# A change to a kernel

A Trainium2 kernel in raw Bass. Each change is traced through the code before it is run; then its result is given, and at the end why.

## The inputs

From the reference program:

~~~python
D_MODEL = 1024
BATCH = 1
SEQ = 128
DEPTH = 1
DEC_BATCH = 1
DEC_SEQ = 512
PAST_LEN = 128
GRID_W = 64
HG_HEADS = 4
HG_DK = 128
HG_DV = 128
HG_CHUNK = 64
DA_HEADS = 4
DA_DQK = 64
DA_DV = 2 * DA_DQK
Q_BLOCK = 128
N_EXPERTS = 16
EC_CAPACITY = 2
D_FF_EXPERT = 1024
ROPE_BASE = 10000.0
EPS = 1e-6
HG_W = HG_HEADS * HG_DK
HG_WV = HG_HEADS * HG_DV
DA_WQK = DA_HEADS * 2 * DA_DQK
DA_WV = DA_HEADS * DA_DV
SPLIT_SIZES = (HG_W, HG_W, HG_W, HG_WV, HG_WV, DA_WQK, DA_WQK, DA_WV, 2 * D_MODEL)
N_IN = sum(SPLIT_SIZES)
kernel_name = 'hybrid_hgrn2_diffattn_ec_moe_diffusion_step'
_drawn_inputs = setup_inputs
def setup_inputs(seed: int = 0) -> dict:
    key = jax.random.key(seed)
    ks = jax.random.split(key, 26)
    def nrm(k, shape, s):
        return jax.random.normal(k, shape, jnp.float32) * s
    D = D_MODEL
    return {
        'x_prompt': nrm(ks[0], (BATCH, SEQ, D), 1.0),
        'x_sample': nrm(ks[1], (DEC_BATCH, DEC_SEQ, D), 1.0),
        'cache_k': nrm(ks[2], (DEC_BATCH, DEPTH, PAST_LEN, DA_HEADS, 2, DA_DQK), 1.0),
        'cache_v': nrm(ks[3], (DEC_BATCH, DEPTH, PAST_LEN, DA_HEADS, DA_DV), 1.0),
        'state_hgrn': nrm(ks[4], (DEC_BATCH, DEPTH, 2, HG_HEADS, HG_DK, HG_DV), 0.5),
        'c': nrm(ks[5], (DEC_BATCH, D), 1.0),
        'c_ctx': nrm(ks[6], (D,), 1.0),
        'norm1_w': 1.0 + nrm(ks[7], (DEPTH, D), 0.02),
        'norm2_w': 1.0 + nrm(ks[8], (DEPTH, D), 0.02),
        'w_mod': nrm(ks[9], (DEPTH, D, 6 * D), 0.5 * D ** -0.5),
        'b_mod': nrm(ks[10], (DEPTH, 6 * D), 0.02),
        'w_in': nrm(ks[11], (DEPTH, D, N_IN), D ** -0.5),
        'b_gate': nrm(ks[12], (DEPTH, 2 * D), 0.02),
        'hgrn_lb_logits': nrm(ks[13], (2, DEPTH + 1, HG_W), 0.1),
        'hgrn_norm_w': 1.0 + nrm(ks[14], (DEPTH, HG_HEADS, HG_DV), 0.02),
        'qk_norm_w': 1.0 + nrm(ks[15], (DEPTH, 2, DA_DQK), 0.02),
        'diff_lambda': nrm(ks[16], (DEPTH, 4, DA_DQK), 0.1),
        'diff_subln_w': 1.0 + nrm(ks[17], (DEPTH, DA_DV), 0.02),
        'w_branch_hgrn': nrm(ks[18], (DEPTH, HG_WV, D), HG_WV ** -0.5),
        'w_branch_attn': nrm(ks[19], (DEPTH, DA_WV, D), DA_WV ** -0.5),
        'w_out': nrm(ks[20], (DEPTH, D, D), D ** -0.5),
        'router_w': nrm(ks[21], (DEPTH, D, N_EXPERTS), D ** -0.5),
        'w_exp_gate': nrm(ks[22], (DEPTH, N_EXPERTS, D, D_FF_EXPERT), D ** -0.5),
        'w_exp_up': nrm(ks[23], (DEPTH, N_EXPERTS, D, D_FF_EXPERT), D ** -0.5),
        'w_exp_down': nrm(ks[24], (DEPTH, N_EXPERTS, D_FF_EXPERT, D), D_FF_EXPERT ** -0.5),
    }
def setup_inputs(seed=0):
    import zlib
    import numpy as np
    out = dict(_drawn_inputs(seed))
    spreads = {}
    factors = {'cache_k': 3.467,
     'cache_v': 2.863,
     'state_hgrn': 8.0,
     'norm1_w': 3.01,
     'norm2_w': 8.0,
     'b_gate': 8.0,
     'hgrn_norm_w': 8.0,
     'qk_norm_w': 2.776,
     'diff_lambda': 7.664,
     'diff_subln_w': 25.076}
    for name, (base, spread) in spreads.items():
        noise = np.random.default_rng([zlib.crc32(name.encode()), seed]).standard_normal(out[name].shape)
        drawn = base * np.exp(spread * noise) if base else spread * noise
        out[name] = jnp.asarray(drawn.astype(out[name].dtype))
    for name, factor in factors.items():
        out[name] = (out[name] * factor).astype(out[name].dtype)
    return out
~~~

## The kernel

This version passes the check below. Parts that the changes do not touch are left out, as marked.

~~~python
from contextlib import ExitStack
import concourse.bass as bass
from concourse import mybir
F32 = mybir.dt.float32
F32R = mybir.dt.float32r
U32 = mybir.dt.uint32
U8 = mybir.dt.uint8
I32 = mybir.dt.int32
ALU = mybir.AluOpType
ACT = mybir.ActivationFunctionType
AX_X = mybir.AxisListType.X
P = 128
# ... lines 13 to 15 left out
T = NCTX + NLAT
NT = T // P
H = 4
# ... lines 19 to 28 left out
K_ID, K_MASK, K_RESET, K_SEL, K_COS, K_SIN = 0, 128, 128 + 14 * 64, 1664, 2048, 2304
# ... lines 30 to 32 left out
def fused_step(nc, A, outs):
# ... lines 34 to 39 left out
    with ExitStack() as ctx:
        def sem(name):
            return ctx.enter_context(nc.semaphore(name))
        N_ARENA = 30680
        arena = ctx.enter_context(nc.sbuf_tensor("arena", [P, N_ARENA], F32))[:, :]
        top = [0]
        def take(n):
            a = arena[:, top[0]:top[0] + n]
# ... lines 48 to 52 left out
        o_x = top[0]
# ... lines 54 to 57 left out
        sg = sg_flat.rearrange("p (h i n) -> p h i n", h=H, i=NT)
        oh = sg_flat.rearrange("p (h t) -> p h t", h=H)
        oa = take(2560).rearrange("p (h t) -> p h t", h=H)
        mg = arena[:, o_vso + 2560:o_vso + 7680].rearrange("p (c t) -> p c t", c=8)
        const = take(K_N - 14 * 64 + M8)
        o_st = top[0] - 512
# ... lines 64 to 72 left out
        reset = late(K_RESET, T)
# ... lines 74 to 95 left out
        modc = take(96).rearrange("p (q c) -> p q c", c=2)
# ... lines 97 to 100 left out
        ones = arena[:, top[0]:top[0] + P]
        ssq, rsq = take(80).rearrange("p (n e) -> p n e", e=8), take(80).rearrange("p (n e) -> p n e", e=8)
        negh = take(8)
        mx = take(2)
        nm, zz = [take(2) for _ in range(2)], [take(2) for _ in range(2)]
        rz = [take(2) for _ in range(3)]
        mix = take(1)
        sso, rso = take(1), take(1)
        ss5, rs5 = take(5), take(5)
        rmx, rzz, rrz = take(5), take(5), take(5)
        o_mrow = top[0]
        mrow = take(512)
        gst = [take(320) for _ in range(2)]
        state0 = arena[:, o_st:o_st + 1024].rearrange("p (d h e) -> p d h e", d=2, h=H)
        def part(base, n):
            return X[:, base:base + n]
        xnT = part(0, 5120).rearrange("p (k t) -> p k t", k=KD)
# ... lines 118 to 124 stand in the diff
        cv = part(8192, 512)
        ckT = part(8704, 512).rearrange("p (h t) -> p h t", h=H)
        pm = [[part(9216, 640), part(9856, 640)], [part(10496, 640), part(11904, 640)]]
        ATs = part(11136, 640)
        onb = part(11776, 128)
        lamv = part(7680, 256).rearrange("p (r e) -> p r e", r=4)
        lamp = part(7936, 128).rearrange("p (r e) -> p r e", r=2)
        sqq = part(9216, 512)
        qn = part(9728, 512)
        zr = part(10752, 512)
        QB = part(11264, 1280).rearrange("p (d t) -> p d t", d=2)
        sqo = part(8064, 128)
        Fb = part(0, 1280).rearrange("p (d t) -> p d t", d=2)
        Kb = part(1280, 1280).rearrange("p (d t) -> p d t", d=2)
        qh = part(2560, 640)
        bb = part(3200, 1280).rearrange("p (d t) -> p d t", d=2)
# ... lines 141 to 148 left out
        og = [Fb[:, 1, :]] * (H - 1) + [part(10624, 640)]
# ... lines 150 to 159 left out
        G1 = arena[:, o_vso:o_vso + 2048].rearrange("p (c n) -> p c n", c=2)
        m0 = o_vso + 2560
        vals = arena[:, m0 + 128:m0 + 208]
        idxf = arena[:, m0 + 208:m0 + 288]
        idxu = arena[:, m0 + 288:m0 + 368].bitcast(U32)
        gT = arena[:, m0 + 368:m0 + 384]
        iT = arena[:, m0 + 384:m0 + 400].bitcast(U32)
        gcur = arena[:, m0 + 400:m0 + 402]
        icur = arena[:, m0 + 402:m0 + 404].bitcast(U32)
        iscat = arena[:, m0 + 404:m0 + 405].bitcast(U32)
        iscatc = arena[:, m0 + 405:m0 + 406].bitcast(U32)
        iS = arena[:, m0 + 408:m0 + 424].bitcast(U32)
        iC = arena[:, m0 + 424:m0 + 440].bitcast(U32)
        A2f = arena[:, m0 + 512:m0 + 1152].rearrange("p (k t) -> p k t", k=KD)
        B2f = arena[:, m0 + 1152:m0 + 1792].rearrange("p (k t) -> p k t", k=KD)
        G2 = arena[:, m0 + 1792:m0 + 2816]
        xg = arena[:, m0 + 2816:m0 + 3840]
        aa = arena[:, m0 + 3840:m0 + 4864]
# ... lines 178 to 193 left out
        brow = arena[:, o_vso + 2048:o_vso + 2560]
        yq = [v_hg, arena[:, o_vso + 2560:o_vso + 5120].rearrange("p (i n) -> p i n", i=NT)]
# ... lines 196 to 204 left out
        def bank(b):
            return PS[:, 512 * b:512 * b + 512]
# ... lines 207 to 215 left out
        def use(key, pr, units=2, beside=0):
# ... lines 217 to 220 left out
        def piece(key, srcs, split=True):
# ... lines 222 to 227 left out
        def mod_piece(j, s):
            piece(("mod", j, s), [(0, 512, 4, rows(w_mod, 512 * j, 512, 4 * s, 4))], split=False)
        def mod_pieces(j):
            for s in range(2):
                mod_piece(j, s)
        ITER = [(h, i) for h in range(H) for i in range(NT)]
        NI = len(ITER)
        STEPS = []
        FIRST = (0, 2, 1, 3)
        piece(("mod", 0, 0), [(1024, 512, 2, rows(w_mod, 0, 512, 2, 2))], split=False)
        mod_piece(0, 1)
        for j in FIRST[1:]:
            mod_pieces(j)
            if j == 2:
                piece(("tok", 0, 0), [(0, 512, 4, rows(w_in, TOK[0], 512, 0, 4))])
        STEPS += [("mod", 0), ("xT", 0), ("hi", ("tok", 0, 0)), ("mod", 2), ("xT", 1), ("modc", 0), ("xT", 2), ("modc", 2),
                  ("lo", ("tok", 0, 0)),
                  ("mod", 1), ("xT", 3), ("xT", 4), ("hf", 0), ("mod", 3), ("modc", 1), ("modc", 3), ("hf", 1)]
        def gl_piece(c):
            piece(("gl", c), [(0, 256, 8, rows(w_in, C_GL + 256 * c, 256, 0, 8))])
        def head_pieces(h):
            piece(("f", h), [(0, 128, 8, rows(w_in, C_FF + 128 * h, 128, 0, 8)), (1024, 128, 8, rows(w_in, C_FB + 128 * h, 128, 0, 8))])
            piece(("q", h), [(0, 128, 8, rows(w_in, C_HQ + 128 * h, 128, 0, 8))])
        def br_piece(b, n):
            w = A[("w_branch_hgrn", "w_branch_attn")[b]][0]
            piece(("br", b, n), [(0, 512, 4, rows(w, 512 * n, 512, 0, 4))])
        def out_piece(n, s):
# ... lines 255 to 278 stand in the diff
        br_piece(1, 1)
        br_piece(0, 1)
        out_piece(0, 0)
        mod_piece(5, 0)
        out_piece(0, 1)
        mod_piece(5, 1)
        out_piece(1, 0)
        out_piece(1, 1)
        order = [k for k, _, sp in PIECES if sp]
        split(*order[1])
        for n in range(10):
            g, s = n // 2, n % 2
            split(*order[n + 2])
# ... lines 292 to 300 stand in the diff
            STEPS.append(("glv", k // 2, k % 2))
        at_da = {2: ("gl", 2), 4: ("gl", 3), 8: ("gl", 4), 12: ("f", 0), 16: ("q", 0), 19: ("gl", 5)}
        at_half = {n: n + 1 for n in range(-1, 19)} | {20: 20, 21: 21}
        for n in range(-1, NI + 2):
            STEPS.append(("da", n))
            if n - 1 in at_da:
                STEPS.append(("lo", at_da[n - 1]))
            if n in at_da:
                STEPS.append(("hi", at_da[n]))
            if n in at_half:
                half(at_half[n], 3)
                drain(at_half[n])
            if n == 19:
                STEPS.append(("pf", 0, 0, 0))
        def projections(h):
            return [("pf", h, 0, 0), ("pf", h, 0, 1), ("pf", h, 1, 0), ("pf", h, 1, 1), ("pq", h, 0), ("pq", h, 1)]
        STEPS += projections(0)[1:2] + [("f", 0, 0)] + projections(0)[2:4] + [("f", 0, 1)] + projections(0)[4:6]
        STEPS.append(("kb", 0))
        split("f", 1)
        STEPS += [("q", 0), ("qs", 0)]
        half(22, 2)
# ... lines 322 to 328 stand in the diff
            for lv in range(LEVELS):
                STEPS.append(("lev", h, lv))
                if (h, lv) in LEVEL_SPLITS:
                    split(*LEVEL_SPLITS[h, lv])
                if lv == 2 and h:
                    STEPS.append(("oTe", h - 1))
                if todo:
                    STEPS.append(todo.pop(0))
# ... lines 337 to 354 stand in the diff
                    drain(28 + lv // 2)
                if h == H - 1 and lv in (0, 2, 4):
# ... lines 357 to 364 stand in the diff
            STEPS.append(("prep2", h))
            if h + 1 < H:
# ... lines 367 to 374 stand in the diff
            if h + 1 < H:
                STEPS.append(("qs", h + 1))
                k = (25, 27, 28)[h]
                half(k, 3)
                drain(k)
            else:
                STEPS.append(("lo", ("br", 1, 0)))
                STEPS += [("ol", kt) for kt in range(4, 8)]
                STEPS.append(("hi", ("br", 0, 0)))
# ... lines 384 to 391 stand in the diff
        STEPS += [("ol", kt) for kt in range(4)]
        LATE = [4, 5, 10, 11]
        for c in range(8):
            if c >= 2:
                STEPS.append(("my", c))
            if c == 3:
                split("br", 0, 1)
            STEPS.append(("mrg", c))
            if c in (1, 4):
                split(*{1: ("br", 1, 1), 4: ("out", 0, 0)}[c])
            STEPS += [("sum", *p) for p in {0: [(4, 0), (4, 1)], 2: [(4, 2)], 3: [(4, 3)], 4: [(5, 0)], 5: [(5, 1)]}.get(c, ())]
        split("out", 0, 1)
        STEPS += [("sum", 5, 2), ("sum", 5, 3), ("modg", 4)]
        split("out", 1, 0)
        STEPS += [("out", 0, 0), ("out", 0, 1), ("modg", 5)]
# ... lines 407 to 417 left out
        for j in LATE[2:]:
            mod_pieces(j)
        STEPS += [("rt", 2), ("rt", 3), ("hT", 4), ("aff", 0), ("h2e", 4), ("mod", 10), ("rt", 4), ("g2", 10), ("aff", 1), ("eh",),
                  ("mod", 11), ("top",)]
        def modpair(j):
            return j // 2 if j < 4 else {5: 3, 6: 0, 7: 0, 8: 0, 9: 1, 10: 0, 11: 0}.get(j, 2)
        def colpair(j):
            return 2 if j == 9 else 3 if j in (6, 7, 8) else modpair(j)
        def opair(h):
            return 0 if h + 1 < H else 3
        def mrow_of(j):
            return mrow2 if j in (2, 3) else mrow
        for st in STEPS:
            k = st[0]
            if k == "mod":
                j = st[1]
                use(("modrow", j), modpair(j))
            elif k == "g2":
                use(("g2", 10), 1)
            elif k == "modg":
                j = st[1]
                use(("g1", j, 0), modpair(j), 1)
                use(("g1", j, 1), modpair(j), 1, 1)
            elif k == "modc":
                if st[1] == 9:
                    use(("modcol", 9), 2, 1, 1)
                else:
                    use(("modcol", st[1]), colpair(st[1]))
# ... lines 446 to 464 left out
            elif k == "diag":
# ... lines 466 to 476 left out
            elif k == "gl":
                pr = st[3]
                if pr == 3:
                    use(("gl", st[1], st[2]), pr)
                else:
                    use(("gl", st[1], st[2]), pr, 1, 1)
# ... lines 483 to 501 left out
        def begin(pe, key):
            if USE[key][1]:
                pe.wait_ge(free[USE[key][0]], USE[key][1])
        def wrote(ins, key):
            return ins.then_inc(full[USE[key][0]], USE[key][3])
# ... lines 507 to 514 left out
        s_sum, s_bias = sem("s_sum"), sem("s_bias")
# ... lines 516 to 541 left out
        s_icq, s_xgm, s_rt, s_ebl2, s_tbl = (sem(n) for n in ("s_icq", "s_xgm", "s_rt", "s_ebl2", "s_tbl"))
        s_er = [sem(f"s_er{s}") for s in range(NRE)]
        s_eh, s_el, s_eu = sem("s_eh"), sem("s_el"), sem("s_eu")
        s_icp, s_gath, s_xgT, s_xgf, s_xgh, s_xgl = (sem(n) for n in ("s_icp", "s_gath", "s_xgT", "s_xgf", "s_xgh", "s_xgl"))
        s_gt_e, s_up, s_dn, s_silu, s_a, s_aT, s_afc, s_ahi, s_alo, s_y, s_scat, s_gcp = (sem(n) for n in (
            "s_gt_e", "s_up", "s_dn", "s_silu", "s_a", "s_aT", "s_afc", "s_ahi", "s_alo", "s_y", "s_scat", "s_gcp"))
        rawfill = {}
        count = [0] * NRAW
        for n, (key, srcs, split) in enumerate(PIECES):
            count[n % NRAW] += 16 * len(srcs)
            rawfill[key] = count[n % NRAW]
        modno = {}
        for key, srcs, split in PIECES:
            if not split:
                modno[key] = len(modno) + 1
        used, nw, nr = {}, 0, 0
# ... lines 558 to 564 stand in the diff
                    used[key] = (s_rused, nr)
                else:
                    used[key] = (full[modpair(key[1])], USE[("modrow", key[1])][2])
            elif k in ("tok", "out"):
                if k == "out" and key[1] == 1:
                    used[key] = (full[0], USE["ot", NT - 1][2])
                elif key[2] == 0:
                    nw += 1
                    used[key] = (s_wused, nw)
                else:
                    used[key] = (full[2], USE[(k, key[1], 4)][2])
            elif k == "f":
                used[key] = (full[0], USE[("f", key[1], 1)][2])
            elif k == "q":
                used[key] = (full[1], USE[key][2])
            elif k == "gl":
                pr, _, made, _ = USE["gl", 2 * key[1] + 1, 1]
                used[key] = (full[pr], made)
            elif k == "br":
                c = 4 * key[2] + 3
                u = ("mx", "my")[key[1]], c
                used[key] = (full[USE[u][0]], USE[u][2])
# ... lines 587 to 594 left out
        for part in ("hi", "lo"):
            assert [st[1] for st in STEPS if st[0] in ("sp", part)] == SPLITS
        def gl_bank(c, b):
            pr = USE["gl", c, b][0]
# ... lines 599 to 610 left out
        def crossed(base, lv, mine):
            n, half = T * (2 << lv) // P, 64 >> lv
            off = o_x + base + (half if mine else 0)
            row = n - 1 if mine else n + 1
            a = arena[:, off:off + 2 * row * half].rearrange("p (d m b) -> p d m b", d=2, b=half)
# ... lines 616 to 618 left out
        def _(sp):
# ... lines 620 to 628 left out
            def load(n):
                key, srcs, split = PIECES[n]
                if n >= NRAW:
# ... lines 632 to 634 left out
                    else:
                        sp.wait_ge(*used[old])
                for off, cols, k, src in srcs:
                    dst = raw[n % NRAW][:, off:off + cols * k].rearrange("p (k n) -> p k n", k=k)
                    sp.dma_start(dst, src).then_inc(s_raw[n % NRAW], 16)
# ... lines 640 to 645 left out
            def load_small(dst, src, sig):
                sp.dma_start(dst, src).then_inc(sig, 16)
            load_small(*small[0], s_small)
            load_small(*small[1], s_small)
            sp.dma_start(raw[0][:, 0:1024].rearrange("p (k n) -> p k n", k=2), rows(w_mod, 0, 512, 0, 2)).then_inc(s_m0, 16)
            load(0)
            load(1)
            load_x(0)
            load(2)
            load_x(1)
            load_x(2)
            load(3)
            load_x(3)
            load(4)
            load_x(4)
            for n in range(5, 9):
                load(n)
# ... lines 663 to 669 stand in the diff
                    sp.wait_ge(s_qr, 2 * NT)
                    sp.dma_start(new_k[0, 0].rearrange("t h m d -> t (h m d)"), kctx).then_inc(s_nk, 16)
                    for d in range(2):
                        sp.dma_start(state0[:, d], A["state_hgrn"][0, 0, d].rearrange("h k e -> k h e")).then_inc(s_st0, 16)
                if n == out_at["nv"]:
                    sp.wait_ge(free[USE[("tok", 2, 0)][0]], USE[("tok", 2, 0)][2])
                    sp.dma_start(new_v[0, 0].rearrange("t h d -> t (h d)"), vd[:, 0, :]).then_inc(s_nv, 16)
                if n == RAWNO[("mod", 4, 1)]:
                    filled(sp, ("o", H - 1))
                    load_brow(4)
                if n == RAWNO[("br", 1, 1)]:
                    for b in range(2):
                        sp.wait_ge(s_gst[b], 16 * 16)
                    for c in range(8):
                        sp.dma_start(gate[:, c::8, :], gl_raw[c::8].rearrange("j p t -> p j t")).then_inc(s_gin[c], 16)
                if n == RAWNO[("mod", 5, 1)]:
# ... lines 686 to 688 left out
                for k in STORES.get(PIECES[n][0], ()):
                    sp.wait_ge(free[USE["gl", k // 2, k % 2][0]], USE["gl", k // 2, k % 2][2])
# ... lines 691 to 705 left out
            def epiece(w, e, k, slot):
                src = w[bass.ds(e, 1), bass.ts(k, 2 * P), :].rearrange("a (k p) n -> p (a k) n", p=P)
                sp.dma_start(eraw[slot].rearrange("p (k n) -> p k n", k=2), src).then_inc(s_er[slot], 16)
# ... lines 709 to 711 left out
            for n in range(8):
                if n == NRE - NRAW:
# ... lines 714 to 716 left out
                    sp.wait_ge(*used[("mod", LATE[-1], 1)])
# ... lines 718 to 735 left out
            sp.wait_ge(s_st, 16 * H)
        @block.gpsimd
        def _(pool):
# ... lines 739 to 760 left out
            for h in range(H):
# ... lines 762 to 802 left out
        def _(act):
# ... lines 804 to 812 left out
            def hi(key):
                n, w = SPLITNO[key], width(key)
                landed(act, key)
                if n >= NHL:
                    act.wait_ge(*used[SPLITS[n - NHL]])
                a.activation(hl(key)[0][:, 0:w], rawv(key)[:, 0:w], ACT.Copy).then_inc(s_hi, 1)
            def evac(dst, key, func=ACT.Copy, src=None, **kw):
                filled(act, key)
                release(a.activation(dst, src, func, **kw), key)
# ... lines 822 to 833 left out
                a.activation(EWh[n % NEW], eraw[n % NRE], ACT.Copy).then_inc(s_eh, 1)
            for n, st in enumerate(STEPS):
                k = st[0]
                if k in ("sp", "hi"):
                    hi(st[1])
                elif k == "mod":
                    j = st[1]
                    if j not in (6, 7, 8):
                        evac(mrow_of(j)[0:2, :], ("modrow", j), src=bank(2 * modpair(j))[0:2, :])
                    if j == 0:
                        square_x(1)
                        square_x(2)
                        square_x(3)
                    if j == 2:
                        square_x(4)
# ... lines 849 to 857 stand in the diff
                        evac(G1[:, c, 512 * (j - 4):512 * (j - 3)], ("g1", j, c), src=bank(2 * modpair(j) + c))
                elif k == "hf":
                    for kt in range(4 * st[1], 4 * st[1] + 4):
                        act.wait_ge(s_hf, kt + 1)
                        a.activation(act_hi[:, kt, :], xnT[:, kt, :], ACT.Copy).then_inc(s_hh, 1)
                elif k == "tok" and st[2] == 1:
                    g = st[1]
                    for i in range(NT):
                        key = ("tok", g, i)
                        if g < 2:
                            filled(act, key)
                            if g or i:
                                act.wait_ge(s_rdq, 5 * g + i)
                            a.activation(sqq, bank(i), ACT.Square).then_inc(s_sqq, 1)
                        elif g == 2:
                            evac(vd[:, i, :], key, src=bank(i))
                        elif g == 3:
                            evac(v_hg[:, i, :], key, src=bank(i))
                        else:
                            if i == 0:
                                act.wait_ge(s_nk, 16)
                            evac(sg[:, :, i, :], key, ACT.Silu, src=bank(i).rearrange("p (h n) -> p h n", h=H))
                elif k == "qkT":
                    act.wait_ge(s_hl, KD)
                    for i in range(NT):
                        dst = (qT, kT)[st[1]][:, :, P * i:P * i + P]
                        evac(dst, ("qkT", st[1], i), src=bank(6 + i % 2).rearrange("p (h t) -> p h t", h=H))
                elif k == "da":
# ... lines 886 to 899 left out
                    if 0 <= n < NI:
# ... lines 901 to 903 left out
                        evac(ATs[:, 0:nk], ("AT", n), src=pair(2)[:, 0:nk])
# ... lines 905 to 908 left out
                elif k == "f":
                    h, d = st[1], st[2]
                    if h and d == 0:
                        act.wait_ge(s_scan, h)
                        filled(act, ("diag", h - 1))
                    evac(halves(Fb[:, d, :]), st, ACT.Sigmoid, src=as2(pair(1 - d)))
# ... lines 915 to 922 left out
                elif k == "qs":
# ... lines 924 to 926 left out
                    evac(halves(qh), ("q", h), ACT.Silu, src=as2(pair(1)))
# ... lines 928 to 939 left out
                elif k == "states":
                    h = st[1]
                    for d in range(2):
                        evac(kTs[:, d, 0:512], ("kT", h, d), src=bank(6 + d))
                elif k == "sqr":
                    h = st[1]
                    if h + 1 < H:
# ... lines 947 to 949 left out
                elif k == "oTe":
                    h = st[1]
                    evac(oh[:, h, :], ("oT", h), src=pair(opair(h))[:, 0:T], scale=hnw[:, h:h + 1])
                elif k == "glv":
# ... lines 954 to 956 left out
                    filled(act, ("gl", c, b))
                    release(a.activation(gst[b], gl_bank(c, b)[:, 0:320], ACT.Identity, bias=bgate[:, c:c + 1]), ("gl", c, b))
                elif k == "ol":
                    kt = st[1]
                    if kt == 4:
                        filled(act, ("gl", 15, 1))
# ... lines 963 to 981 left out
                elif k == "aff":
# ... lines 983 to 985 left out
                    if g == 0:
                        act.wait_ge(s_work, 1)
                        evac(work[0:NE, :], ("affT", 0), src=bank(2)[0:NE, :])
                elif k == "h2e":
# ... lines 990 to 992 left out
                    for kt in range(KD):
                        ins = a.activation(h2[q % 2][:, kt, :], pair(USE["hT", q][0])[:, P * kt:P * kt + P], ACT.Identity,
                                           scale=A2[:, kt, 0:1], bias=modc[:, 24 + kt, 0:1])
# ... lines 996 to 1026 left out
            evac(G2s[0:CAP, 512:1024], ("g2", 11), src=bank(5)[0:CAP, :])
# ... lines 1028 to 1044 left out
        def _(dve):
# ... lines 1046 to 1052 left out
            def own(sig):
                count[sig.name] = count.get(sig.name, 0) + 1
# ... lines 1055 to 1125 left out
            def middle(lv):
                n, half = T * (2 << lv) // P, 64 >> lv
                off = o_x + B_BB + half - 1
                a = arena[:, off:off + 2 * (T + 1)].rearrange("p (d m) -> p d m", d=2)[:, :, 0:T:2 * half]
# ... lines 1130 to 1137 left out
            def place(h, lv):
# ... lines 1139 to 1141 left out
                src = pair(2 + lv % 2)[:, 0:T].rearrange("p (c t) -> p c t", c=NT)
                release(v.copy_predicated(attn.rearrange("p (c t) -> p c t", c=NT), msk, src), key)
                read(key)
            def diagonal(h):
                key = ("diag", h)
# ... lines 1147 to 1150 left out
            def weighted(j, part):
                s, k0 = part // 2, 2 * (part % 2)
                if part == 0 and j == 4:
                    filled(dve, ("o", H - 1))
                    link(v.memset(ones, 1.0))
                if part == 0 and j == 5:
                    for b in range(2):
                        dve.wait_ge(s_gst[b], 16 * 16)
                landed(dve, ("mod", j, s))
                w = rawv(("mod", j, s)).rearrange("p (k n) -> p k n", k=4)
                for kk in (k0, k0 + 1):
                    kt = 4 * s + kk
                    for c in range(2):
                        out, by = wsum[j][:, c, :], cond[:, kt, c:c + 1]
                        if kt == 0:
                            ins = v.tensor_scalar(out, w[:, kk, :], by, None, ALU.mult)
                        else:
                            ins = v.scalar_tensor_tensor(out=out, in0=w[:, kk, :], scalar=by, in1=out, op0=ALU.mult, op1=ALU.add)
                        if kk == 3 and c == 1:
                            ins.then_inc(s_sum, 1)
# ... lines 1171 to 1177 stand in the diff
                        if c == 0:
                            link(ins)
                    ins.then_inc(s_bias, 1)
                    own(s_bias)
            def residual(key, src, i, n_, nh):
                filled(dve, key)
                y = yt[n_ % 2]
                release(v.tensor_tensor(y, src, G1[:, min(i, 1), 512 * nh:512 * nh + 512], ALU.mult), key)
                read(key)
                xx = x1[:, i, 512 * nh:512 * nh + 512]
                v.tensor_tensor(xx, xx, y, ALU.add).then_inc(s_x1, 1)
                own(s_x1)
            def modulate_2(q):
                c = min(LAST[q], 1)
                key = ("hT", q)
# ... lines 1193 to 1199 left out
                v.tensor_tensor(h2_, h2_, modc[:, 24:32, c:c + 1].broadcast_to([P, KD, P]), ALU.add).then_inc(s_h2, 1)
# ... lines 1201 to 1221 left out
                link(v.tensor_tensor(lamp, v4[:, :, 0, :], v4[:, :, 1, :], ALU.mult))
                v.tensor_reduce(lam[:, 0:2], lamp, AX_X, ALU.add).then_inc(s_lame, 1)
                own(s_lame)
            def modulate(kt):
                for c, tok in ((1, slice(P, T)), (0, slice(0, P))):
                    ins = v.tensor_scalar(xnT[:, kt, tok], xnT[:, kt, tok], A1[:, kt, c:c + 1], modc[:, kt, c:c + 1], ALU.mult, ALU.add)
                    if c:
                        link(ins)
                ins.then_inc(s_hf, 1)
                own(s_hf)
            def lo_x(kt):
                dve.wait_ge(s_hh, kt + 1)
                v.tensor_tensor(act_lo[:, kt, :], xnT[:, kt, :], act_hi[:, kt, :].bitcast(F32), ALU.subtract).then_inc(s_hl, 1)
                own(s_hl)
            for n, st in enumerate(STEPS):
# ... lines 1237 to 1243 stand in the diff
                    release(v.tensor_tensor(modc[:, 4 * j:4 * j + 4, :], src, bcol[:, 4 * j:4 * j + 4].unsqueeze(2).broadcast_to([P, 4, 2]),
                                            ALU.add), ("modcol", j))
                    read(("modcol", j))
                    if j in (2, 3):
# ... lines 1248 to 1254 stand in the diff
                    weighted(st[1], st[2])
                elif k == "xT":
                    i = st[1]
                    key = ("xT", i)
                    filled(dve, key)
                    release(v.tensor_copy(xnT[:, :, P * i:P * i + P], pair(USE[key][0]).rearrange("p (k t) -> p k t", k=KD)), key)
                    read(key)
                    if i == 0:
                        norm_x(1)
                        norm_x(2)
                    if i == 1:
                        norm_x(3)
                    if i == 2:
                        norm_x(4)
                elif k == "hf":
# ... lines 1270 to 1312 left out
                elif k == "q":
                    h = st[1]
                    dve.wait_ge(s_ln, h + 1)
                    link(v.tensor_tensor_scan(bb[:, 0, :], reset, Fb[:, 0, :], 0.0, ALU.mult, ALU.add))
                    v.tensor_tensor_scan(bb[:, 1, ::-1], reset, Fb[:, 1, ::-1], 0.0, ALU.mult, ALU.add).then_inc(s_scan, 1)
                    own(s_scan)
                elif k == "pre":
# ... lines 1320 to 1399 left out
                elif k == "mrg":
                    c = st[1]
                    if c == 0:
                        dve.wait_ge(s_st, 16 * H)
# ... lines 1404 to 1422 left out
                elif k == "out" and st[2] == 1:
                    dve.wait_ge(s_x1in, 16 * (NT + 1))
                    dve.wait_ge(free[modpair(4)], USE[("g1", 4, 1)][2])
                    for i in range(NT):
                        residual(("out", 0, i), bank(i), i, i, 0)
                elif k == "ot" and st[2] == 1:
                    q = st[1]
                    if q == 0:
                        v.memset(work[0:CTXR.stop, :], -1.0).then_inc(s_work, 1)
                        own(s_work)
                        dve.wait_ge(free[modpair(5)], USE[("g1", 5, 1)][2])
# ... lines 1434 to 1460 left out
                elif k == "top":
# ... lines 1462 to 1482 left out
                    for dst, src in ((A2f, A2), (B2f, modc[:, 24:32, :])):
                        link(v.tensor_copy(dst[:, :, 0:CAP_LAT], src[:, :, 1:2].broadcast_to([P, KD, CAP_LAT])))
                        link(v.tensor_copy(dst[:, :, CAP_LAT:CAP], src[:, :, 0:1].broadcast_to([P, KD, CAP_CTX])))
# ... lines 1486 to 1555 left out
        def _(pe):
# ... lines 1557 to 1565 left out
            def turn_row(j):
                begin(pe, ("modcol", j))
                pe.wait_ge(free[modpair(j)], USE[("modrow", j)][2])
                for q in range(4):
                    ins = t.transpose(bank(2 * colpair(j) + 1)[:, 2 * q:2 * q + 2], mrow_of(j)[0:2, P * q:P * q + P], ident[0:2, 0:2])
                wrote(ins, ("modcol", j))
            def turn_tokens(i):
                pe.wait_ge(s_xn, i + 1)
                begin(pe, ("xT", i))
                for q in range(KD):
                    ins = t.transpose(pair(USE[("xT", i)][0])[:, P * q:P * q + P], xt[i % 4][:, P * q:P * q + P], ident)
                wrote(ins, ("xT", i))
            def rows_group(kind, g, s):
# ... lines 1579 to 1581 left out
                for i in range(NT):
                    if s == 0:
                        begin(pe, (kind, g, i))
# ... lines 1585 to 1592 left out
                    if s == 1:
                        wrote(ins, (kind, g, i))
# ... lines 1595 to 1610 left out
            def scores(n):
                h, i = ITER[n]
                for m in range(2):
                    r = slice(64 * m, 64 * m + 64)
                    begin(pe, ("s", n, m))
# ... lines 1616 to 1621 left out
                    wrote(ins, ("s", n, m))
            def branch_gate(j, out, bias):
                begin(pe, ("g2", j))
                t.matmul(out, sel[0:2, 2, :], mrow[0:2, :], start=True, stop=False)
                wrote(t.matmul(out, sel[0:1, 0, :], bias[0:1, :], start=False, stop=True), ("g2", j))
            pe.wait_ge(s_small, 32)
            for n, st in enumerate(STEPS):
                k = st[0]
                if k == "mod":
# ... lines 1631 to 1633 left out
                    begin(pe, ("modrow", j))
                    for s in range(2):
                        if j == 0 and s == 0:
                            pe.wait_ge(s_m0, 16)
                        else:
                            landed(pe, ("mod", j, s))
                        w = rawv(("mod", j, s)).rearrange("p (k n) -> p k n", k=4)
                        for kk in range(4):
                            kt = 4 * s + kk
                            if j == 0 and kt == 2:
                                landed(pe, ("mod", 0, 0))
                            ins = t.matmul(bank(2 * modpair(j))[0:2, :], cond[:, kt, :], w[:, kk, :], start=kt == 0, stop=kt == 7)
                        if s == 0:
                            ins.then_inc(s_rused, 1)
                        if j == 1 and s == 0:
                            turn_tokens(3)
                            turn_tokens(4)
                    wrote(ins, ("modrow", j))
                elif k == "g2":
                    pe.wait_ge(free[0], USE["modrow", 10][2])
                    pe.wait_ge(s_brow, 48)
                    branch_gate(10, bank(2), brow)
                elif k == "modg":
                    j = st[1]
                    pe.wait_ge(s_bias, j - 3)
# ... lines 1659 to 1672 stand in the diff
                elif k == "xT":
                    if st[1] < 3:
                        turn_tokens(st[1])
                elif k in ("tok", "out"):
                    rows_group(*st)
                elif k == "qkT":
                    g = st[1]
                    for i in range(NT):
                        pe.wait_ge(s_qr, 5 * g + i + 1)
                        begin(pe, ("qkT", g, i))
                        for h in range(H):
                            ins = t.transpose(bank(6 + i % 2)[:, P * h:P * h + P], yq[g][:, i, P * h:P * h + P], ident)
                        wrote(ins, ("qkT", g, i))
                elif k == "da":
                    n_ = st[1]
                    if n_ == -1:
# ... lines 1689 to 1705 left out
                    if 0 <= n_ < NI:
                        nt = NT if ITER[n_][1] else 1
                        pe.wait_ge(s_A, n_ + 1)
                        begin(pe, ("AT", n_))
# ... lines 1710 to 1714 left out
                    if 0 <= n_ < NI:
                        wrote(ins, ("AT", n_))
                    elif n_ >= NI:
                        ins.then_inc(s_oaT, 1)
                elif k == "pf":
# ... lines 1720 to 1722 left out
                    if b == 0:
                        begin(pe, ("f", h, d))
                    ins = column_half(1 - d, b, wh, wl, 0, 8)
                    if b == 1:
                        wrote(ins, ("f", h, d))
                elif k == "pq":
# ... lines 1729 to 1731 left out
                    if b == 0:
                        begin(pe, ("q", h))
                    ins = column_half(1, b, wh, wl, 0, 8)
                    if b == 1:
                        wrote(ins, ("q", h))
                elif k == "diag":
                    h = st[1]
                    pe.wait_ge(s_ksum, h + 1)
                    begin(pe, st)
# ... lines 1741 to 1743 left out
                    wrote(ins, st)
                elif k == "lev":
                    h, lv = st[1], st[2]
                    pe.wait_ge(s_qk, LEVELS * h + lv + 1)
                    begin(pe, st)
# ... lines 1749 to 1751 left out
                    wrote(ins, st)
                elif k == "states":
                    h = st[1]
                    pe.wait_ge(s_ksb, h + 1)
                    for d in range(2):
                        begin(pe, ("kT", h, d))
                        for s, c in enumerate(OF_DIR[d]):
                            ins = t.transpose(bank(6 + d)[:, P * s:P * s + P], E[0][:, d, P * c:P * c + P], ident)
                        wrote(ins, ("kT", h, d))
                    hs = slice(P * h, P * h + P)
                    for d in range(2):
                        begin(pe, ("U", h, d))
# ... lines 1764 to 1766 left out
                        wrote(ins, ("U", h, d))
                elif k == "o":
                    h = st[1]
                    hs = slice(P * h, P * h + P)
                    begin(pe, ("o", h))
# ... lines 1772 to 1781 left out
                    wrote(ins, ("o", h))
                elif k == "oT":
                    h = st[1]
                    pe.wait_ge(s_og, h + 1)
                    begin(pe, ("oT", h))
                    for c in range(NT):
                        ins = t.transpose(pair(opair(h))[:, P * c:P * c + P], og[h][:, P * c:P * c + P], ident)
                    wrote(ins, ("oT", h))
                elif k == "gl":
# ... lines 1791 to 1793 left out
                    key = ("gl", c // 2)
                    pe.wait_ge(s_lo, SPLITNO[key] + 1)
                    wh, wl = (w[:, :, P * (c % 2):P * (c % 2) + P] for w in both(key, 8))
                    begin(pe, ("gl", c, b))
# ... lines 1798 to 1800 left out
                    wrote(ins, ("gl", c, b))
                elif k in ("my", "mrg"):
# ... lines 1803 to 1809 left out
                    begin(pe, u)
                    wrote(columns(USE[u][0], wh, wl, 4 * b, 4, u == ("mx", 0)), u)
                elif k == "ot":
# ... lines 1813 to 1816 left out
                    if part_ == 0:
                        begin(pe, ("ot", q))
# ... lines 1819 to 1822 left out
                    if part_ == 1:
                        wrote(ins, ("ot", q))
                elif k == "hT":
                    q_ = st[1]
                    pe.wait_ge(s_xn2, q_ + 1)
                    begin(pe, st)
                    for q in range(KD):
                        ins = t.transpose(pair(USE[st][0])[:, P * q:P * q + P], xn2[q_ % 2][:, P * q:P * q + P], ident)
                    wrote(ins, st)
                elif k == "rt":
                    q = st[1]
                    g = q // 4
                    if q in (0, 4):
                        begin(pe, ("logits", g))
# ... lines 1837 to 1843 left out
                    if q >= 3:
                        wrote(ins, ("logits", g))
                    else:
                        ins.then_inc(s_rt, 1)
                elif k == "aff":
                    g = st[1]
                    pe.wait_ge(s_aff, g + 1)
                    begin(pe, ("affT", g))
                    for n_, j in enumerate(range(GROUP[g].start, GROUP[g].stop)):
                        ins = t.transpose(bank(2 + g)[0:NE, P * n_:P * n_ + P], aff[:, j, :], ident)
                    wrote(ins, ("affT", g))
                elif k == "top":
                    pe.wait_ge(s_gi, 1)
                    begin(pe, ("gi",))
# ... lines 1858 to 1861 left out
                    wrote(t.transpose(bank(7)[0:CAP_CTX, NE:2 * NE], vals[CTXR, CTXC], idc), ("gi",))
# ... lines 1863 to 1909 left out
            pe.wait_ge(free[0], USE["modrow", 11][2])
# ... lines 1911 to 1936 left out
    for lv in range(LEVELS):
# ... lines 1938 to 1967 left out
def kernel(**inputs):
# ... lines 1969 to 1979 left out
    laid = {"const": tables(), "cols": columns_of(x),
            "ckT": _np.ascontiguousarray(x["cache_k"].reshape(NPAST, H, 2 * DQK).transpose(2, 1, 0).reshape(P, H * NPAST))}
# ... lines 1982 to 1990 left out
    return tuple(r.results[0][f"out_{i}_dram"] for i in range(len(_OUTS)))
~~~

## The check

Each version is built for the chip and then run in the instruction-level simulator with its race detector on. The run must end, and the outputs must be finite and agree with the reference within bounds. A version can fail by a data race, a semaphore race, a deadlock, NaN or inf, wrong values, a read of memory that it has not written, or a refusal by the build. The simulator fills memory that was never written with NaN and refuses most reads of bytes that still belong to an earlier tile.

## Change 1, to the kernel above

~~~diff
--- before.py
+++ after.py
@@ -118,7 +118,9 @@
         xt = [part(b, 1024) for b in (5120, 6144, 9216, 10240)]
         sq1 = part(11264, 1024)
         mrow2 = arena[:, o_vso:o_vso + 512]
-        wsum = {j: arena[:, o:o + 1024].rearrange("p (c n) -> p c n", c=2) for j, o in ((4, o_st), (5, o_mrow), (9, o_x + 11264))}
+        wsum = {j: arena[:, o:o + 1024].rearrange("p (c n) -> p c n", c=2)
+                for j, o in ((6, o_x + 11264), (7, o_x + 10240), (8, o_x + 11264), (9, o_x + 10240), (4, o_st), (5, o_mrow))}
+        SUMMED = tuple(wsum)
         qT = part(0, 2560).rearrange("p (h t) -> p h t", h=H)
         kT = part(2560, 2560).rearrange("p (h t) -> p h t", h=H)
         vd = part(5120, 2560).rearrange("p (i n) -> p i n", i=NT)
@@ -255,24 +257,24 @@
             piece(("out", n, s), [(0, 512, 4, rows(A["w_out"][0], 512 * n, 512, 4 * s, 4))])
         def split(*key):
             STEPS.append(("sp", key))
+        SUM_AT = {4: [(6, 0)], 5: [(6, 1)], 6: [(7, 0), (7, 1)], 7: [(8, 0)], 8: [(8, 1), (9, 0)], 9: [(9, 1)]}
         for g in range(5):
             for s in range(2):
                 if (g, s) != (0, 0):
                     piece(("tok", g, s), [(0, 512, 4, rows(w_in, TOK[g], 512, 4 * s, 4))])
-                if g == 4:
-                    mod_piece(9, s)
+                for p in SUM_AT.get(2 * g + s - 2, ()):
+                    mod_piece(*p)
         for c in range(5):
             gl_piece(c)
+            for p in SUM_AT.get(c + 8, ()):
+                mod_piece(*p)
         head_pieces(0)
         gl_piece(5)
         head_pieces(1)
-        mod_pieces(6)
         gl_piece(6)
         head_pieces(2)
-        mod_pieces(7)
         head_pieces(3)
         gl_piece(7)
-        mod_pieces(8)
         br_piece(1, 0)
         br_piece(0, 0)
         mod_pieces(4)
@@ -292,9 +294,11 @@
             STEPS.append(("tok", g, s))
             if s == 0 and g in (1, 2):
                 STEPS.append(("qkT", g - 1))
+            for j, s in SUM_AT.get(n, ()):
+                STEPS += [("sum", j, 2 * s), ("sum", j, 2 * s + 1)]
             if n in (6, 7):
-                STEPS += [("sum", 9, 2 * (n - 6)), ("sum", 9, 2 * (n - 6) + 1)]
-        STEPS.append(("modc", 9))
+                STEPS.append(("modc", n))
+        STEPS += [("modc", 8), ("modc", 9)]
         def half(k, pr):
             STEPS.append(("gl", k // 2, k % 2, pr))
         def drain(k):
@@ -322,7 +326,7 @@
         half(23, 2)
         drain(22)
         drain(23)
-        STEPS += [("mod", 6), ("pre", 0), ("diag", 0)]
+        STEPS += [("pre", 0), ("diag", 0)]
         LEVEL_SPLITS = {(0, 2): ("q", 1), (0, 4): ("gl", 6), (0, 6): ("f", 2), (1, 2): ("q", 2), (2, 0): ("f", 3), (2, 2): ("q", 3), (2, 4): ("gl", 7)}
         for h in range(H):
             todo = projections(h + 1) if h + 1 < H else []
@@ -337,18 +341,10 @@
                 if h + 1 < H and lv in (3, 5):
                     STEPS.append(("f", h + 1, lv // 2 - 1))
                 if lv == 0:
-                    if h == 0:
-                        STEPS.append(("modr", 6))
                     if h == 1:
                         drain(26)
-                    if h == 0:
-                        STEPS.append(("modc", 6))
-                    if h >= 2:
-                        STEPS.append(("modv", 5 + h))
                     if h:
                         STEPS.append(("sqr", h - 1))
-                if lv == 1 and h == 0:
-                    STEPS.append(("modv", 6))
                 if lv == 1 and h:
                     STEPS += [("sqg", h - 1), ("oT", h - 1)]
                 if h == H - 1 and lv in (2, 4, 6):
@@ -357,8 +353,6 @@
                     half(29 + lv // 2, 1)
             if h == 0:
                 half(24, 0)
-            elif h + 1 < H:
-                STEPS.append(("mod", 6 + h))
             STEPS.append(("prep", h))
             if h + 1 < H:
                 STEPS.append(("kb", h + 1))
@@ -367,8 +361,6 @@
                 STEPS.append(("q", h + 1))
                 if h == 0:
                     drain(24)
-                else:
-                    STEPS.append(("modr", 6 + h))
             else:
                 STEPS.append(("hi", ("br", 1, 0)))
             STEPS.append(("states", h))
@@ -384,8 +376,6 @@
             STEPS.append(("o", h))
             if h + 1 < H:
                 STEPS += [("pre", h + 1), ("diag", h + 1)]
-                if h:
-                    STEPS.append(("modc", 6 + h))
             if h == 0:
                 half(26, 3)
         STEPS += [("sqr", H - 1), ("my", 0), ("sqg", H - 1), ("oT", H - 1), ("lo", ("br", 0, 0)), ("my", 1), ("oTe", H - 1)]
@@ -558,7 +548,7 @@
         for key, _, _ in PIECES:
             k = key[0]
             if k == "mod" and key[1] in wsum:
-                used[key] = (s_sum, 2 * (9, 4, 5).index(key[1]) + key[2] + 1)
+                used[key] = (s_sum, 2 * SUMMED.index(key[1]) + key[2] + 1)
             elif k == "mod":
                 if key[2] == 0:
                     nr += 1
@@ -663,7 +653,7 @@
             for dst, src in small[2:]:
                 load_small(dst, src, s_late)
             STORES = {("gl", 3): range(0, 4), ("gl", 4): range(4, 8), ("f", 0): range(8, 12), ("q", 0): range(12, 16), ("gl", 5): range(16, 20),
-                      ("mod", 6, 0): (20, 21), ("mod", 6, 1): (22, 23), ("mod", 7, 0): (24, 25, 26), ("gl", 7): (27,), ("mod", 4, 0): range(28, 32)}
+                      ("gl", 6): (20, 21), ("f", 2): (22, 23), ("q", 3): (24, 25, 26), ("gl", 7): (27,), ("mod", 4, 0): range(28, 32)}
             out_at = {"nk": RAWNO[("tok", 3, 1)], "nv": RAWNO[("tok", 4, 1)]}
             for n in range(9, len(PIECES) - 1):
                 if n == out_at["nk"]:
@@ -849,9 +839,6 @@
                 elif k == "g2":
                     act.wait_ge(s_mgl, 8)
                     evac(G2s[0:CAP, 0:512], ("g2", 10), src=bank(2)[0:CAP, :])
-                elif k == "modr":
-                    j = st[1]
-                    evac(mrow[0:2, :], ("modrow", j), src=bank(2 * modpair(j))[0:2, :])
                 elif k == "modg":
                     j = st[1]
                     for c in range(2):
@@ -1171,7 +1158,7 @@
                             own(s_sum)
                         else:
                             link(ins)
-                if part == 3 and j < 9:
+                if part == 3 and j < 6:
                     dve.wait_ge(s_brow, 16 * (j - 3))
                     for c in range(2):
                         ins = v.tensor_tensor(wsum[j][0:1, c, :], wsum[j][0:1, c, :], brow[0:1, :], ALU.add)
@@ -1237,7 +1224,7 @@
                 k = st[0]
                 if k in ("sp", "lo"):
                     lo(st[1])
-                elif k == "modv" or k == "modc" and st[1] not in (6, 7, 8):
+                elif k == "modc":
                     j = st[1]
                     filled(dve, ("modcol", j))
                     src = bank(2 * colpair(j) + 1)[:, 0:8].rearrange("p (q c) -> p q c", c=2)
@@ -1248,7 +1235,7 @@
                         k0 = 4 * (j - 2)
                         link(v.scalar_tensor_tensor(out=A1[:, k0:k0 + 4, :], in0=modc[:, 8 + k0:12 + k0, :], scalar=1.0,
                                                     in1=n1c[:, k0:k0 + 4].unsqueeze(2).broadcast_to([P, 4, 2]), op0=ALU.add, op1=ALU.mult))
-                    if j == 8:
+                    if j == 9:
                         link(v.scalar_tensor_tensor(out=A2, in0=modc[:, 32:40, :], scalar=1.0,
                                                     in1=n2c.unsqueeze(2).broadcast_to([P, 8, 2]), op0=ALU.add, op1=ALU.mult))
                 elif k == "sum":
@@ -1659,14 +1646,16 @@
                     for w_ in range(2):
                         begin(pe, ("g1", j, w_))
                         wrote(t.matmul(bank(2 * modpair(j) + w_), ones, wsum[j][:, w_, :], start=True, stop=True), ("g1", j, w_))
-                elif k == "modc" and st[1] == 9:
+                elif k == "modc" and st[1] >= 6:
+                    j = st[1]
                     pe.wait_ge(s_late, 80)
-                    begin(pe, ("modcol", 9))
-                    pe.wait_ge(*used[("mod", 9, 1)])
+                    begin(pe, ("modcol", j))
+                    pe.wait_ge(*used[("mod", j, 1)])
                     for q in range(4):
                         for c in range(2):
-                            ins = t.matmul(bank(5)[:, 2 * q + c:2 * q + c + 1], wsum[9][:, c, P * q:P * q + P], reset[:, 1:2], start=True, stop=True)
-                    wrote(ins, ("modcol", 9))
+                            out = bank(2 * colpair(j) + 1)[:, 2 * q + c:2 * q + c + 1]
+                            ins = t.matmul(out, wsum[j][:, c, P * q:P * q + P], reset[:, 1:2], start=True, stop=True)
+                    wrote(ins, ("modcol", j))
                 elif k == "modc":
                     if st[1] != 3:
                         turn_row(st[1])
~~~

### Trace

1. Hunks in order.
 - wsum: adds 6 and 8 at X columns 11264..12288, and 7 and 9 at 10240..11264. SUMMED is the order 6,7,8,9,4,5.
 - PIECES: mod 6..9 are interleaved with tok and gl pieces; the later mod 6, 7, 8 pieces go.
 - STEPS: sums for 6..9 are placed in the tok loop. modc 6 comes at n=6, modc 7 at n=7, and modc 8 and 9 after the loop.
 - Old ("mod",6..8), modr, modv and modc steps are removed.
 - used: the s_sum index follows SUMMED.
 - STORES: three groups of gate stores move to ("gl",6), ("f",2), ("q",3).
 - ACT: the modr branch is removed. DVE: bias only for j<6, one modc branch, A2 at j==9. PE: modc j>=6 uses matmuls from wsum.

2. Is s_sum numbered as it is incremented? `2 * SUMMED.index(key[1]) + key[2] + 1` gives (6,0)=1, (6,1)=2, (7,0)=3, (7,1)=4, (8,0)=5, (8,1)=6, (9,0)=7, (9,1)=8, (4,0)=9, up to (5,1)=12. `weighted` increments only at `kk == 3 and c == 1`, so once per (j,s), in its odd part. STEPS run (6,0) at n=4, (6,1) at n=5, (7,0),(7,1) at n=6, (8,0) at n=7, (8,1),(9,0) at n=8, (9,1) at n=9, then 4 and 5 in the mrg loop. The two orders are equal.

3. Do piece loads and consumption run in one order? With tok index 2g+s, SUM_AT[index-2] follows the tok piece: tok6,(6,0),tok7,(6,1),tok8,(7,0),(7,1),tok9,(8,0),gl0,(8,1),(9,0),gl1,(9,1),gl2. The steps at n split order[n+2] and then sum SUM_AT[n]: n=4 takes tok6 and (6,0); n=6 takes tok8, (7,0), (7,1); n=9 takes gl1, (9,1). The lists agree piece for piece, so a wait on an older raw slot never names a later consumer. Mod pieces carry split=False, so `order` keeps its sequence. The total of pieces stays the same (eight for 6..9), so the slot phase at the expert loads is kept.

4. SP waits inside that range. Before tok(3,1) SP waits `s_qr` at 10, produced by the work of tok steps n<=3. Before tok(4,1) it waits for the release of ("tok",2,0), the ACT evacuation at n=5, which needs only tok pieces up to index 5. Neither needs a piece behind the wait.

5. s_rused: removed steps for 6..8 each gave one increment in `if s == 0: ins.then_inc(s_rused, 1)`. The `elif k == "mod"` branch counts nr only for keys outside wsum, now 0,2,1,3,10,11. The remaining mod steps run in that order, so both sides lose three.

6. Reuse of wsum: can sum(8,0) at n=7 overwrite wsum[6] while PE reads it? PE modc 6 stands at n=6, after `pe.wait_ge(*used[("mod", j, 1)])`, s_sum>=2. DVE reaches its own modc 6 at n=6 and runs `filled(dve, ("modcol", j))` before sum(8,0). The last PE matmul carries the increment, and the Trainium skill's TensorE page says matmuls complete in program order, so all eight reads are over. The same holds for 7 and 9: DVE modc 7 ends n=7 and sum(9,0) is at n=8. The riskiest new write closes on that line.

7. Earlier owners of those columns. 11264..12288 was sq1, written by ACT squares; the printed norm steps on DVE are long past by n=4, and the old wsum[9] used the same columns. 10240..11264 held xt[3], transposed by `turn_tokens(3)` and waited for in DVE's xT step, and zr at 10752..11264. Is zr still in use at sum(7,0), n=6, perhaps on another engine? Its users are left out. However `landed(dve, ("mod", 7, 0))` waits for a DMA that SP issues after tok(3,1), hence after `sp.wait_ge(s_qr, 2 * NT)`. Whatever produced s_qr for q and k is therefore ordered first. wsum[6] starts at 11264, just past zr's end. kctx's address is left out, but `act.wait_ge(s_nk, 16)` guards the sg write, which suggests that it lies in sg.

8. Later owners. pm[0][1] (9856..10496), pm[1][0] (10496..11136), ATs (11136..11776) and pm[1][1] (11904..12544) overlap both sums. PE emits modc 8 and 9 before the scores of the da steps, and the probabilities and ATs depend on filled scores. Matmul completion order again puts the wsum reads first. QB and og come later still.

9. PSUM. colpair(6..8)=3, so the column output is in bank 7, as in the old turn_row. At n=6 the tok groups occupy banks 0..4 and the last qkT use of banks 6,7 was at n=4. `begin(pe, ("modcol", j))` waits for the pair's earlier releases in STEPS order, and the default two units match one write and one release. modc 9 keeps bank 5 with `use(("modcol", 9), 2, 1, 1)`. Its accumulation groups are single matmuls with start and stop, so the flag clearing that the PSUM skill page describes destroys no partial sum.

10. Deadlock between DVE and PE at n=6: DVE waits for PE modc 6, which follows tok(3,0). That group needs the split made at n=4 and banks evacuated by ACT at n=5. modc 7 likewise needs the split of n=5. No later DVE step is required.

11. STORES and gst. Stores 20,21 go right after the load of gl6, which now directly follows q1, as mod(6,0) did. Stores 22,23 follow the load of f2, and ACT's drain 24 near the end of head 0 needs store 22; SP reaches it after issuing gl6 and f2. Does ACT's drain 26 at (h=1, lv=0), which reuses the buffer of 24, hang on store 24 now placed behind the load of q3? SP must first issue q2, f3 and q3. q3's raw wait names the piece NRAW before it; the split of f2 is at (0,6), and q2 is split later, at (1,2), f3 at (2,0). A ring of three or more slots suffices, and `xN` loads 0..8 with mod rows two pieces at a time would suggest that many, though NRAW itself is left out. Store 24 is issued before the wait on 26 in the loop, so 26 can drain. Drain 27 needs store 25, in the same group; drain 28 needs 26; store 27 stays at gl7.

12. Correction to step 11: no line named `xN` exists. The evidence is `raw[0]` and `raw[n % NRAW]`, with early mod steps needing two landed pieces at once; that points to a ring of at least two, and step 11 needs three.

13. Values. `reset[:, 1:2]` is the column already used for mod 9 as the sum over partitions, after `s_late` 80. Output column 2q+c matches DVE's `"p (q c)"` view. bcol is added in the one modc branch, so dropping the row bias for j>=6 is consistent. A2 reads modc 32:40, rows of j=8 and 9; with modc 8 before modc 9, j==9 is the right place, and the preceding `read(("modcol", j))` covers the writes. The address of A2 is left out; its earlier write time rests on that buffer being its own, as modc's `take(96)` is.

14. Operands: the DVE sums read SBUF raw and SBUF wsum with a [P,1] scalar, as for 9 before. PE takes fp32 SBUF and writes PSUM. No space is added.

15. No fault was found. The riskiest access is sum(8,0) over wsum[6], closed by `filled(dve, ("modcol", j))`; next is wsum[7] over zr, closed through SP's s_qr wait. The residue is unseen aliasing of A2 or of columns 10240..10752. The forecast is that the version passes.

Verdict before the run: it passes the check (chance of passing: 86 in 100).

### Result

The version passed the check. It also gave the right result on a Trainium2 chip.

## Why change 1 passed

A near version deadlocked:

~~~text
DeadlockException: Deadlock detected!
simulate(): machine quiescent with 47 timeline(s) still parked — deadlock:
  core 0 I-2131: parked on SemWait { wait: SyncWait { sync_type: semaphore, id: 113, ant_name: Some("s_hi"), wait_mode: sem_ge_imm, wait_value: Some(8), wait_reg: None }, receive_overhead_ns: 7 }
  core 0 I-4490: parked on SemWait { wait: SyncWait { sync_type: semaphore, id: 104, ant_name: Some("psum_free0"), wait_mode: sem_ge_imm, wait_value: Some(14), wait_reg: None }, receive_overhead_ns: 29 }
[cut]
~~~

From that version to this one:

~~~diff
--- before.py
+++ after.py
@@ -654,5 +654,5 @@
                 load_small(dst, src, s_late)
             STORES = {("gl", 3): range(0, 4), ("gl", 4): range(4, 8), ("f", 0): range(8, 12), ("q", 0): range(12, 16), ("gl", 5): range(16, 20),
-                      ("mod", 6, 0): (20, 21), ("mod", 6, 1): (22, 23), ("mod", 7, 0): (24, 25, 26), ("gl", 7): (27,), ("mod", 4, 0): range(28, 32)}
+                      ("gl", 6): (20, 21), ("f", 2): (22, 23), ("q", 3): (24, 25, 26), ("gl", 7): (27,), ("mod", 4, 0): range(28, 32)}
             out_at = {"nk": RAWNO[("tok", 3, 1)], "nv": RAWNO[("tok", 4, 1)]}
             for n in range(9, len(PIECES) - 1):
@@ -840,7 +840,4 @@
                     act.wait_ge(s_mgl, 8)
                     evac(G2s[0:CAP, 0:512], ("g2", 10), src=bank(2)[0:CAP, :])
-                elif k == "modr":
-                    j = st[1]
-                    evac(mrow[0:2, :], ("modrow", j), src=bank(2 * modpair(j))[0:2, :])
                 elif k == "modg":
                     j = st[1]
~~~

The place most easily broken is SP's order of work. At a keyed piece, SP runs `sp.wait_ge(free[USE["gl", k // 2, k % 2][0]], ...)`. Its store can go only after ACT has drained gate half k, so no piece that SP loads after that wait may be needed before that drain. The change loads `("mod", 6, 0)` between tok(3,0) and tok(3,1), while halves 20 and 21 are made only around the end of the da loop. The new keys `("gl", 6): (20, 21), ("f", 2): (22, 23), ("q", 3): (24, 25, 26)` put the waits back after q1, near the places they had before.

The near version kept `("mod", 6, 0): (20, 21)`. SP would then wait there for half 20, and tok(3,1) could never load. Splits are numbered tok(0,0) = 1 to tok(3,1) = 8, and each `hi` adds one to `s_hi`. The message shows a wait for `s_hi` at 8, exactly the split whose piece is behind SP's wait. Half 20 needs the da steps, which come after the tok steps: a cycle. The message is cut and does not print SP's own wait; the wait on `psum_free0` at 14 is likely downstream. The removed `modr` branch has no step left. The rule comes from the code.

The trace in hindsight. Step 11 decided it: it followed the new store keys through SP's order, though it never tried the old keys, and step 15 ranked wsum reuse as riskiest instead.

Step 11 is false in citing "`xN` loads 0..8", a name the code lacks; step 12 withdraws it. Step 12 is false in "early mod steps needing two landed pieces at once": PE waits for each half in turn, and `s_rused` frees the first after its own matmuls. So a ring of two is not shown by that line. Step 4 is false in saying that the ACT evacuation at n=5 "needs only tok pieces up to index 5": `split(*order[n + 2])` stands before that tok step, so ACT must first run `hi` on tok(3,1), index 7. SP issues that piece before tok(4,1), so the step's conclusion holds. Step 2 puts all the sums of 4 and 5 in the mrg loop, but `("sum", 5, 2), ("sum", 5, 3)` follow the loop; the order it gives is unchanged.

The pass settles, for the simulator, that NRAW suffices and that the reuse of X columns and A2 is ordered. Steps 7, 9, 11 and 13 rested partly on left-out lines; kctx in sg was a guess.

To carry over. When pieces move earlier in a load queue, check every table keyed by those pieces for waits that the same queue performs there, and whether what they wait for needs a later piece.
